# A change to a kernel

A Trainium2 kernel in raw Bass. Each change is traced through the code before it is run; then its result is given, and at the end why.

## The inputs

From the reference program:

~~~python
D_MODEL = 1024
BATCH = 1
SEQ = 256
DEPTH = 2
HEAD_DIM = 64
N_HEADS_A = 8
N_HEADS_B = 8
N_KV_B = 2
GQA_GROUP = N_HEADS_B // N_KV_B
DILATED_BRANCHES = ((128, 1), (512, 4), (2048, 16))
SWA_WINDOW = 128
BLK = 128
ROPE_THETA = 10000.0
D_FF = 3584
N_EXPERTS = 8
TOP_K = 2
RMS_EPS = 1e-5
WIDTH_A = N_HEADS_A * HEAD_DIM
WIDTH_B = N_HEADS_B * HEAD_DIM
KV_WIDTH_B = N_KV_B * HEAD_DIM
MIX_WIDTH = WIDTH_A + WIDTH_B
IN_SIZES = (WIDTH_A, WIDTH_A, WIDTH_A, WIDTH_B, KV_WIDTH_B, KV_WIDTH_B)
IN_WIDTH = sum(IN_SIZES)
IN_SPLITS = tuple(int(c) for c in np.cumsum(IN_SIZES)[:-1])
N_DENSE = (DEPTH + 1) // 2
N_MOE = DEPTH // 2
DEPTH_2 = 1
CTX_LEN = 256
GRID_W = 64
N_HEADS = 8
D_ATTN = N_HEADS * 2 * HEAD_DIM
D_HYENA = D_MODEL
SHORT_CONV = 3
FILTER_EMB = 33
FILTER_ORDER = 64
DECAY_TARGET = 1e-2
FAST_DECAY_PCT = 0.3
SLOW_DECAY_PCT = 1.5
D_FF_2 = 2816
Q_BLOCK = 128
N_MOD = 9
N_PROJ = 3 * D_HYENA + 3 * D_ATTN + 2 * D_MODEL
EPS = 1e-6
_drawn_inputs = setup_inputs
def setup_inputs(seed=0):
    out = dict(first_inputs(seed))
    for name, value in second_inputs(seed + 1).items():
        if name != "x":
            out[name + "_2"] = value
    return out
def setup_inputs(seed=0):
    import zlib
    import numpy as np
    out = dict(_drawn_inputs(seed))
    spreads = {}
    factors = {'mix_norm_a': 3.757,
     'mix_norm_b': 3.913,
     'sinks': 4.783,
     'ffn_norm': 3.191,
     'final_norm': 2.795,
     'b_ada_2': 3.733,
     'norm_g_2': 4.8,
     'hy_conv_b_2': 36.881,
     'filt_b1_2': 4.479,
     'filt_b2_2': 4.377,
     'filt_b3_2': 3.135,
     'filt_freq_2': 8.0,
     'lambda_k1_2': 24.632,
     'subln_g_2': 64.0,
     'lambda_q2_2': 3.835,
     'lambda_k2_2': 6.613}
    for name, (base, spread) in spreads.items():
        noise = np.random.default_rng([zlib.crc32(name.encode()), seed]).standard_normal(out[name].shape)
        drawn = base * np.exp(spread * noise) if base else spread * noise
        out[name] = jnp.asarray(drawn.astype(out[name].dtype))
    for name, factor in factors.items():
        out[name] = (out[name] * factor).astype(out[name].dtype)
    return out
~~~

## The kernel

This version passes the check below. Parts that the changes do not touch are left out, as marked.

~~~python
import math
from contextlib import ExitStack
import numpy as np
import concourse.bass as bass
from concourse import mybir
F32 = mybir.dt.float32
F32R = mybir.dt.float32r
I32 = mybir.dt.int32
U32 = mybir.dt.uint32
ALU = mybir.AluOpType
ACT = mybir.ActivationFunctionType
X = mybir.AxisListType.X
P = 128
SEQ = 256
D = 1024
KC = D // P
TILES = SEQ // P
HD = 64
THETA = 10000.0
FF = 3584
FF2 = 2816
NE = 8
QKV = 2304
BW = 512
FB = 256
NB1 = FF // FB
# ... lines 27 to 59 left out
    first = {k: v for k, v in parts.items()}
    parts = {}
    half = HD // 2
# ... lines 63 to 71 left out
    tt = t[:, None]
# ... lines 73 to 109 left out
def build(nc, t, out, AT1, N1, AT2, N2):
    ctx = ExitStack()
    with ctx:
# ... lines 113 to 118 left out
        with nc.sbuf_tensor("hTR", [P, KC, SEQ], F32R) as hTR:
            pass
        hT = sb("hT", [P, KC, SEQ])
        with nc.sbuf_tensor("hcTR", [P, KC, SEQ], F32R) as hcTR:
# ... lines 123 to 125 left out
        with nc.sbuf_tensor("ringL", [P, 2, KC, BW], F32R) as ringL:
            pass
        ringA = sb("ringA", [P, 2, KC, BW])
        with nc.sbuf_tensor("ringH", [P, 2, KC // 2, BW], F32R) as ringH:
            pass
        ringB = sb("ringB", [P, 2, FB // P, D])
# ... lines 132 to 142 left out
        sg = sb("sg", [P, 2, FB])
        hh = sb("hh", [P, 2, FB])
# ... lines 145 to 156 left out
        AR_N = 18688
        with nc.sbuf_tensor("arena", [P, AR_N], F32) as arena:
            pass
        with nc.sbuf_tensor("arenaR", [P, AR_N], F32R) as arenaR:
            pass
        with nc.sbuf_tensor("xs", [P, 2, KC, SEQ], F32R) as xs:
# ... lines 163 to 165 left out
        xgs = sb("xgs", [P, 2, KC, P], F32R)
        As = sb("As", [P, 2, 2, KC // 2, BW], F32R)
        Bs = sb("Bs", [P, FB // P, 2, D], F32R)
        hds = sb("hds", [P, 2, 2, FB // P, P], F32R)
        f32 = lambda v: v.bitcast(F32)
        def ar(off, *shape):
            n = int(np.prod(shape))
            assert off + n <= AR_N, (off, n)
            v = arena[:, off:off + n]
            if len(shape) == 1:
                return v
            if len(shape) == 2:
                return v.rearrange("p (a b) -> p a b", a=shape[0])
            return v.rearrange("p (a b c) -> p a b c", a=shape[0], b=shape[1])
        vec_row = arow[:, :, :].rearrange("p w n -> p (w n)")
        qkT = ar(0, 14, SEQ)
        S = [ar(3584, 4, 384), ar(5120, 4, 384)]
        PT = ar(6656, 4, 384)
# ... lines 184 to 189 stand in the diff
                return As[:, n % 2, h, :, :]
            if name[:3] == "out" and n == 0:
                return As[:, 1, h, :, :]
            return Bh[:, h, :, :] if n == 1 and name in ("out0", "out1", "wo") else ringH[:, h, :, :]
        xgT = ar(0, KC, P)
        ye = ar(1024, D)
        sel = ar(2048, TILES, P)
# ... lines 197 to 202 stand in the diff
        hs, hd, ha = ar(H0, TILES, D), ar(H0 + 2048, TILES, D), ar(H0 + 4096, TILES, D)
        flt = ar(H0 + 6144, 1024)
        decay = ar(H0 + 6144 + 1024, D)
        H0 -= D
        x0T, uT = ar(H0, KC, SEQ), ar(H0 + 2048, KC, SEQ)
        utok = ar(H0 + 4096, TILES, D)
# ... lines 209 to 234 left out
        ps = ctx.enter_context(nc.psum_tensor("ps", [P, 8, 512], F32))
# ... lines 236 to 241 left out
        ident = k1("ident")
# ... lines 243 to 246 left out
        A_full = [[sem(f"A_full{s}{h}") for h in range(2)] for s in range(2)]
        B_full = [sem(f"B_full{s}") for s in range(2)]
        A_lo_free = sem("A_lo_free")
        tile_done = sem("tile_done")
# ... lines 251 to 258 left out
        silu_done, h_ready, tp_done, hdT_ready, down_done, acc_free = (sem(n) for n in ("silu_done", "h_ready", "tp_done", "hdT_ready", "down_done", "acc_free"))
        A_high, A_split = sem("A_high"), sem("A_split")
        B_high, B_low = sem("B_high"), sem("B_low")
        hd_high = sem("hd_high")
        xs_high, xs_split, xr_high, xr_split, xg_high, xg_split = (sem(n) for n in ("xs_high", "xs_split", "xr_high", "xr_split", "xg_high", "xg_split"))
# ... lines 264 to 269 left out
        gathered, xg_ready, selg_tp, selgT_ready, mixed_back, added = (sem(n) for n in ("gathered", "xg_ready", "selg_tp", "selgT_ready", "mixed_back", "added"))
# ... lines 271 to 281 left out
        a, b, s, f, ja, jd, q, xc = 0, 0, 0, 0, 0, 0, 0, 0
        ph = {}
        A_LANDED, TILES_THROUGH, landed, through = [], [], [[0, 0], [0, 0]], 0
        SPLIT = {}
        def take(nb, loads, tiles):
            nonlocal a, through
            for _ in range(nb):
                landed[a % 2][0] += 16 * loads
                A_LANDED.append(landed[a % 2][0])
                through += tiles
                TILES_THROUGH.append(through)
                a += 1
        def proj(name, nb, tiles=2, by="both", split=False):
            nonlocal ja, jd, q
            ph[name] = dict(a=a, nb=nb, ja=ja, jd=jd, td=through, tiles=tiles, by=by, q=q, name=name)
            q += nb if split else 0
# ... lines 298 to 308 stand in the diff
            s += nb * TILES * times
            f += times
        def ada(name, n, row):
            ph[name] = dict(a=a, td=through, row=row, nb=n)
            for j in range(n):
                ADA[row + j] = a + j, through + j + 1
            take(n, 1, 1)
        ADA = {}
        proj("in0", 5, split=True)
        ada("ada0", 9, 0)
        proj("out0", 2, by="dve", split=True)
        ffn("dense", NB1)
        proj("in1", 5, split=True)
# ... lines 322 to 328 stand in the diff
        ph["z"] = dict(a=a, nb=6, td=through, q=q, name="z")
        q += 6
        take(6, 1, 4)
        proj("hyo", 2, split=True)
# ... lines 333 to 363 left out
        def pairs(eng, nb, first=0, straight=False):
            lo, hi = first // 2, nb // 2
# ... lines 366 to 377 left out
        def blocks(eng, nb, body, head=1):
            m = (nb - 1) // 2
            for i in range(head):
                body(i, 0, False)
                body(i, 1, False)
            with eng.Fori(head, m) as i:
                body(i, 0, False)
# ... lines 385 to 390 stand in the diff
            return ffn_count(p, T, e, i, u, tt, back) + (p["td"] - p["s"])
        def started(v):
            return not isinstance(v, int) or v > 0
        def emptied(p, i, u, tt):
            T = p["tiles"]
# ... lines 396 to 409 left out
        def _(sp):
            w2d = lambda ap: ap.rearrange("(k p) n -> p k n", p=P)
# ... lines 412 to 418 left out
            def load_A(a, n, w, width=BW, first=0):
                v = w2d(w)
                for h in range(2):
                    if a >= 2:
                        half_free(a, h)
                    sl = slice(4 * h, 4 * h + 4)
# ... lines 425 to 431 left out
            def load_ffn(p, wg, wu, wd, e=0, ring=None):
                nb = p["nb"]
                vd = wd.rearrange("(k p) n -> p k n", p=P)
                def A(n, i, u):
                    a0 = p["a"] + u
                    for h in range(2):
                        if isinstance(i, int) and i == 0 and a0 - 2 not in SPLIT:
                            half_free(a0, h)
                        else:
                            sp.wait_ge(A_split, e * (2 * nb) + i * 4 + (2 * (p["q"] + u) - 3 + h))
                        sl = slice(4 * h, 4 * h + 4)
                        sp.dma_start(ringA[:, a0 % 2, sl, 0:FB], w2d(wg)[:, sl, bass.ds(n * FB, FB)]).then_inc(A_full[a0 % 2][h], 16)
                        sp.dma_start(ringA[:, a0 % 2, sl, FB:BW], w2d(wu)[:, sl, bass.ds(n * FB, FB)]).then_inc(A_full[a0 % 2][h], 16)
                def B(n, i, u):
                    b0 = p["b"] + u
# ... lines 447 to 449 left out
                    sp.dma_start(ringB[:, b0 % 2, :, :], vd[:, bass.ds(n * 2, 2), :]).then_inc(B_full[b0 % 2], 16)
                A(0, 0, 0)
                A(1, 0, 1)
                if ring:
                    sp.wait_ge(*ring)
# ... lines 455 to 468 left out
                    B(nb - 1, m, 0)
                else:
                    B(nb - 1, m - 1, 1)
# ... lines 472 to 487 stand in the diff
                    if started(v):
                        sp.wait_ge(B_low, v)
                    sp.dma_start(ringB[:, b0 % 2, :, :], wd(e).rearrange("(k p) n -> p k n", p=P)[:, bass.ds(n * 2, 2), :]).then_inc(B_full[b0 % 2], 16)
# ... lines 491 to 520 left out
            for l in range(2):
                wi = t["w_in"][l * D:(l + 1) * D, :]
                p = ph[f"in{l}"]
                for n in range(5):
                    if l or n:
                        load_A(p["a"] + n, n, wi, FB if n == 4 else BW)
                    if l == 0 and n == 1:
                        sp.dma_start(fnrow[:, :], t["final_norm"].partition_broadcast(P)).then_inc(rows_in, 16)
                        sp.dma_start(sinkr[:, :, :].rearrange("p a b -> p (a b)"), t["sinks"].partition_broadcast(P)).then_inc(rows_in, 16)
                        sp.dma_start(rout[:, :, :], w2d(t["router"])).then_inc(rows_in, 16)
# ... lines 531 to 533 left out
                if l == 1:
                    load_ada(ph["adar"])
                if l == 0:
                    load_ffn(ph["dense"], t["dense_w_gate"], t["dense_w_up"], t["dense_w_down"])
            one = lambda w: lambda e: w[bass.ds(e, 1), :, :].rearrange("o k n -> (o k) n")
            load_experts(ph["moe"], one(t["moe_w_gate"]), one(t["moe_w_up"]), one(t["moe_w_down"]))
            g0 = t["w_ff_in_2"][0:D, 0:FF2], t["w_ff_in_2"][0:D, FF2:2 * FF2], t["w_ff_out_2"][0:FF2, :]
            load_ffn(ph["ff0c"], *g0)
            load_ffn(ph["ff0x"], *g0)
            kvc = lambda n: load_A(ph["kvc"]["a"] + n, n % 2, t["w_in_2"], first=(5 if n < 2 else 4) * D)
            kvc(0)
            kvc(1)
            sp.wait_ge(x_ready, XR["ff0x"])
            sp.dma_start(c2[:, :], t["const2"]).then_inc(c2_in, 16)
            sp.dma_start(flt[0:33, 0:64], t["filt_w1_2"]).then_inc(filt_in, 16)
# ... lines 549 to 576 left out
        def _(pe):
            mm = nc.tensor.matmul
            tr = nc.tensor.transpose
# ... lines 580 to 604 left out
                nb, T = p["nb"], p["tiles"]
# ... lines 606 to 629 left out
                nb, T = p["nb"], p["tiles"]
# ... lines 631 to 648 left out
            def feed(p, lhs, T, e=0, ready=None, xsm=None, after=None, head=1, leads=True, drains=True, rows=None, turns_free=None):
# ... lines 650 to 666 left out
                def gu(i, u, h):
                    a_ = e * (2 * nb) + i * 4 + (2 * (p["q"] + u) + h + 1)
                    for tt in range(T):
                        bank = tt if T == 2 else u
# ... lines 671 to 694 left out
                def down(i, u):
                    first = isinstance(i, int) and i == 0 and u == 0
                    for tt in range(T):
                        buf = tt if T == 2 else u
# ... lines 699 to 708 left out
                        m.then_inc(down_done, 2 // T)
                def body(i, u, last):
                    lead = leads and isinstance(i, int) and i == 0 and u == 0
                    prev = (i, 0) if u else (i - 1, 1)
                    if lead and rows:
                        gu_rows()
                        return
                    gu(i, u, 0)
                    if turns_free and isinstance(i, int):
                        turns_free(2 * i + u)
                    if not lead:
                        turn(*prev)
                    gu(i, u, 1)
                    if not lead:
                        down(*prev)
                    if after and isinstance(i, int):
                        after(2 * i + u)
                    if last and drains:
                        turn(i, u)
                        idle_products(4)
# ... lines 729 to 734 stand in the diff
                    pe.wait_ge(added, 2 * e - 2)
                for half in range(2):
                    for k in range(4):
                        for tt in range(TILES):
                            o = (4 * half + k) * P
                            last = mm(ps[:, 6 + half, k * P:(k + 1) * P], xn[:, tt, o:o + P], sel[:, tt, :], start=tt == 0, stop=tt == TILES - 1)
                    last.then_inc(gathered, 1)
            def scatter(e, tt):
                if tt == 0:
                    pe.wait_ge(selgT_ready, e + 1)
                    pe.wait_ge(acc_free, e + (moe["f"] + 1))
# ... lines 746 to 752 left out
            def expert(e):
                first, final = isinstance(e, int) and e == 0, isinstance(e, int) and e == NE - 1
                def after(n):
                    if n in (2, 3) and not first:
                        scatter(e - 1, n - 2)
                    if n == NB1 - 2:
                        pe.wait_ge(selg_ready, e + 1)
                        for tt in range(TILES):
                            last = tr(ps[:, 3, tt * P:(tt + 1) * P], selg[:, tt, :], ident)
# ... lines 762 to 768 stand in the diff
                if m in COL_OF:
                    if n:
                        pe.wait_ge(spread_copied, units_before(n))
                    both_rows = k1("pick").rearrange("p (w c) -> p w c", w=2)[:, :, 0]
                    for k in range(4):
                        last = mm(ps[:, bank, 2 * k:2 * k + 2], arow[:, n % 2, k * P:(k + 1) * P], both_rows, start=True, stop=True)
                    last.then_inc(spread, 1)
                else:
                    for q, (g, who) in enumerate(GATE_OF[m]):
                        pe.wait_ge(spread_copied, units_before(n) + q)
                        mm(ps[:, bank, :], k1("pick")[:, who * P:(who + 1) * P], arow[:, n % 2, :], start=True, stop=True).then_inc(spread, 1)
            def modulation(n, bank=1):
# ... lines 781 to 784 left out
                a0 = ADA[n][0]
                for k in range(KC):
                    if k % 4 == 0:
                        pe.wait_ge(A_full[a0 % 2][k // 4], A_LANDED[a0])
# ... lines 789 to 793 left out
            def heads(l):
                def head(h):
# ... lines 796 to 799 left out
                def turn_heads(c):
                    pe.wait_ge(rope_ready, 3 * l + (1 if c < 8 else 2 if c < 12 else 3))
                    before = c // 2 - 1 if c < 8 else 3 if c < 10 else c // 2
# ... lines 803 to 882 left out
            split_stream = lambda l, tt, k: xs[:, l, k, tt * P:(tt + 1) * P]
# ... lines 884 to 920 left out
            before, c0 = k1("before"), 2 * NE
# ... lines 922 to 929 left out
            with pe.If(pe.value_load(most[0:1, 0:1], min_val=0, max_val=SEQ) < CAP + 1):
# ... lines 931 to 933 left out
                    expert(e)
                expert(NE - 1)
                idle_products(3)
                for tt in range(TILES):
# ... lines 938 to 945 stand in the diff
                        turn_rows("ff0x", n - 1, hf)
            def x_rows_out(n):
                if n in (2, 3):
                    pe.wait_ge(pn_hi, PN["ff0x"]["hi"] + n - 1)
                    pe.wait_ge(pn_lo, PN["ff0x"]["lo"] + n - 1)
            feed(ph["ff0c"], split_stream, 2, ready=2 * ph["ff0c"]["xc"] + 1, xsm=xs_split, head=2, drains=False, after=x_rows, turns_free=x_rows_out)
            feed(ph["ff0x"], lambda l, tt, k: split_h[l][:, k, tt * P:(tt + 1) * P], 2, ready=2 * ph["ff0x"]["xc"] + 1, xsm=xs_split, leads=False)
            def context_tile(q):
                p, tt = ph["kvc"], q % 2
                a0 = p["a"] + q // 2
                if q >= 2:
                    pe.wait_ge(pj_act, p["ja"] + q - 1)
                for k in range(KC):
                    if tt == 0 and k % 4 == 0:
                        pe.wait_ge(A_full[a0 % 2][k // 4], A_LANDED[a0])
                    m = mm(ps[:, tt, :], hcT[:, k, tt * P:(tt + 1) * P], ringA[:, a0 % 2, k, :], start=k == 0, stop=k == KC - 1)
                    if tt == TILES - 1 and k == 3:
                        m.then_inc(A_lo_free, 1)
                m.then_inc(tile_done, 1)
# ... lines 965 to 1216 left out
        def _(act):
# ... lines 1218 to 1275 left out
                nb, T = p["nb"], p["tiles"]
# ... lines 1277 to 1279 left out
                        act.wait_ge(tile_done, i * (2 * T) + (u * T + tt + 1 + p["td"]))
                        A(dst(tt, n, cols), ps[:, bank(u, tt), 0:cols], func).then_inc(pj_act, 1)
            def A_parts(p, e, i, u, h, fresh=False):
                act.wait_ge(A_full[(p["a"] + u) % 2][h], e * (16 * p["nb"]) + i * 32 + A_LANDED[p["a"] + u])
                if fresh:
                    pass
                elif h == 0:
                    act.wait_ge(A_lo_free, e * p["nb"] + i * 2 + (p["a"] + u))
                else:
                    act.wait_ge(tile_done, e * (2 * p["nb"]) + i * 4 + TILES_THROUGH[p["a"] + u - 1])
                A(As[:, h, 0, :, :], ringA[:, (p["a"] + u) % 2, 4 * h:4 * h + 4, :], ACT.Copy).then_inc(A_high, 1)
# ... lines 1291 to 1298 left out
            def feed(p, T, e=0, ahead=False, head=1, leads=True, drains=True, before=None, split_rows=None):
# ... lines 1300 to 1307 left out
                def body(i, u, last):
                    if before and isinstance(i, int):
                        before(2 * i + u)
                    if not (leads and isinstance(i, int) and i == 0 and u == 0):
                        hidden(*((i, 0) if u else (i - 1, 1)))
                    nxt = (i + 1, 0) if u else (i, 1)
                    if not last or ahead:
                        A_parts(p, e, *nxt, 0)
                    if last and split_rows:
                        split_rows(0)
                    for tt in range(T):
                        act.wait_ge(tile_done, thru(p, T, e, i, u, tt))
                        v = ffn_count(p, T, e, i, u, tt, 3 - T)
                        if started(v):
                            act.wait_ge(h_ready, v)
                        A(sg[:, tt if T == 2 else u, :], ps[:, tt if T == 2 else u, 0:FB], ACT.Silu).then_inc(silu_done, 2 // T)
                    if not last or ahead:
                        A_parts(p, e, *nxt, 1)
                    if last and split_rows:
                        split_rows(1)
                    b0 = p["b"] + u
                    act.wait_ge(B_full[b0 % 2], e * (8 * nb) + i * 16 + 16 * (b0 // 2 + 1))
                    v = ffn_count(p, 2, e, i, u, 1, 1)
                    if started(v):
                        act.wait_ge(down_done, v)
                    A(Bs[:, :, 0, :], ringB[:, b0 % 2, :, :], ACT.Copy).then_inc(B_high, 1)
                    if last and drains:
                        hidden(i, u)
                blocks(act, nb, body, head)
            def spread_row(n, bank=1):
                m, half = n // 2, n % 2
                for q in range(UNITS[n]):
                    act.wait_ge(spread, units_before(n) + q + 1)
                    if m in COL_OF:
                        A(modT[:, COL_OF[m], 4 * half:4 * half + 4, :], ps[:, bank, 0:8].rearrange("p (k w) -> p k w", w=2), ACT.Copy).then_inc(spread_copied, 1)
                    else:
                        A(gateG[:, GATE_OF[m][q][0], half * BW:(half + 1) * BW], ps[:, bank, :], ACT.Copy).then_inc(spread_copied, 1)
            def modulation(n, bank=1):
                act.wait_ge(tile_done, ADA[n][1])
# ... lines 1347 to 1352 stand in the diff
            def keep_y(e):
                act.wait_ge(down_done, e * (2 * NB1) + (ph["moe"]["s"] + 2 * NB1))
                A(ye[:, :], ps[:, 4:6, :].rearrange("p a b -> p (a b)"), ACT.Copy).then_inc(acc_free, 1)
# ... lines 1356 to 1367 stand in the diff
            def rope_tables():
                act.wait_ge(vt_copied, 1)
                A(cT[:, :, 0:2].rearrange("p k w -> p w k"), vcol[:, 0, 96:112].rearrange("p (w k) -> p w k", w=2), ACT.Silu).then_inc(c_silu, 1)
                act.wait_ge(ang_ready, 1)
# ... lines 1372 to 1379 left out
            for l in range(2):
# ... lines 1381 to 1384 left out
                else:
                    act.wait_ge(tile_done, p["td"])
# ... lines 1387 to 1409 left out
                    act.wait_ge(tile_done, p["td"] + 2 * n + 1)
# ... lines 1411 to 1462 left out
                mix, ffn = f"mix{l}", f"ffn{l}"
# ... lines 1464 to 1481 left out
                nxt = ph["dense"] if l == 0 else ph["moe"]
# ... lines 1483 to 1512 left out
                    expert(e)
                expert(NE - 1)
            with act.Else():
# ... lines 1516 to 1523 stand in the diff
            for tt in range(TILES):
                tile_stats("ff0x", tt, x, [(x_ready, XR["final"])])
                tile_root(tt, tt + 1, D, 1e-6)
            def acc_squares(nm, *turned):
                act.wait_ge(*turned)
                act.wait_ge(down_done, ph[nm]["s"] + 2 * NB2)
                squares(lambda tt: ps[:, 4 + 2 * tt:6 + 2 * tt, :].rearrange("p a b -> p (a b)"), 1, 1e-6)
            def x_rows(n):
                if n in (2, 3):
                    tt = n - 2
                    scale, shift = mod_cols(0, 0)
                    act.wait_ge(pn_tp, PN["ff0x"]["tp"] + 2 * tt + 1)
# ... lines 1536 to 1538 left out
                if n == 3:
                    act.wait_ge(pn_hi, PN["ff0x"]["hi"] + 2)
                    act.wait_ge(pn_lo, PN["ff0x"]["lo"] + 2)
                    for h in range(2):
                        A(hcTR[:, 4 * h:4 * h + 4, :], hT[:, 4 * h:4 * h + 4, :], ACT.Copy).then_inc(xs_high, 1)
# ... lines 1544 to 1621 left out
                act.wait_ge(tile_done, p["td"] + 2 * n + 1)
# ... lines 1623 to 1656 left out
                    act.wait_ge(tile_done, p["td"] + tile + 1)
# ... lines 1658 to 1684 left out
                act.wait_ge(tile_done, p["td"] + tt + 1)
# ... lines 1686 to 1690 left out
                act.wait_ge(tile_done, p["td"] + 2 + tt + 1)
# ... lines 1692 to 1719 left out
        def _(dve):
# ... lines 1721 to 1777 left out
                nb, T = p["nb"], p["tiles"]
# ... lines 1779 to 1781 left out
                        dve.wait_ge(tile_done, n * T + tt + 1 + p["td"])
                        V.tensor_copy(dst(tt, n, cols), ps[:, bank(u, tt), 0:cols]).then_inc(pj_dve, 1)
            def add_out(p, n, tt):
                dve.wait_ge(tile_done, 2 * n + tt + 1 + p["td"])
# ... lines 1786 to 1794 left out
            def A_parts(p, e, i, u, h):
                dve.wait_ge(A_high, e * (2 * p["nb"]) + i * 4 + (2 * (p["q"] + u) + h + 1))
                V.tensor_tensor(As[:, h, 1, :, :], ringA[:, (p["a"] + u) % 2, 4 * h:4 * h + 4, :], f32(As[:, h, 0, :, :]), ALU.subtract).then_inc(A_split, 1)
# ... lines 1798 to 1800 left out
            def feed(p, T, e=0, ahead=False, head=1, leads=True, drains=True, after=None, split_rows=None, settles=True):
                nb = p["nb"]
                def hidden(i, u):
                    for tt in range(T):
                        buf = tt if T == 2 else u
                        dve.wait_ge(hd_high, ffn_count(p, T, e, i, u, tt))
                        flat = lambda v: v.rearrange("p a b -> p (a b)")
                        V.tensor_tensor(flat(hds[:, buf, 1, :, :]), ps[:, 2 + tt, 0:FB], f32(flat(hds[:, buf, 0, :, :])), ALU.subtract).then_inc(hdT_ready, 2 // T)
                def body(i, u, last):
                    if not (leads and isinstance(i, int) and i == 0 and u == 0):
                        hidden(*((i, 0) if u else (i - 1, 1)))
                    nxt = (i + 1, 0) if u else (i, 1)
                    if not last or ahead:
                        A_parts(p, e, *nxt, 0)
                    if last and split_rows:
                        split_rows(0)
                    for tt in range(T):
                        buf = tt if T == 2 else u
                        dve.wait_ge(silu_done, ffn_count(p, T, e, i, u, tt))
                        v = ffn_count(p, T, e, i, u, tt, 3 - T)
                        if started(v):
                            dve.wait_ge(tp_done, v)
                        V.tensor_tensor(hh[:, buf, :], sg[:, buf, :], ps[:, buf, FB:BW], ALU.mult).then_inc(h_ready, 2 // T)
                    if not last or ahead:
                        A_parts(p, e, *nxt, 1)
                    if last and split_rows:
                        split_rows(1)
                    dve.wait_ge(B_high, e * nb + i * 2 + (p["b"] + u + 1))
                    V.tensor_tensor(Bs[:, :, 1, :], ringB[:, (p["b"] + u) % 2, :, :], f32(Bs[:, :, 0, :]), ALU.subtract).then_inc(B_low, 1)
                    if after and isinstance(i, int):
                        after(2 * i + u)
                    if last and drains:
                        hidden(i, u)
# ... lines 1834 to 1839 stand in the diff
                flat = lambda v: v[:, bass.ds(e, 1), :].rearrange("p o t -> p (o t)")
                pcol, gcol = (small[:, 346:348], small[:, 348:350]) if gated else (small[:, 350:352], small[:, 352:354])
                V.tensor_copy(pcol, flat(slots))
                V.tensor_copy(gcol, flat(gates)).then_inc(col_ready, 1)
# ... lines 1844 to 1850 left out
            def dispatch(e):
                for half in range(2):
                    dve.wait_ge(gathered, 2 * e + (half + 1))
                    g = vcol[:, 0, 24 + 4 * half:28 + 4 * half].unsqueeze(2).broadcast_to([P, 4, P])
                    V.tensor_tensor(xgT[:, 4 * half:4 * half + 4, :], ps[:, 6 + half, :].rearrange("p (k s) -> p k s", k=4), g, ALU.mult).then_inc(xg_ready, 1)
# ... lines 1856 to 1859 left out
            def rows_part(e, h):
                dve.wait_ge(xg_high, 2 * e + (h + 1))
                V.tensor_tensor(xgs[:, 1, 4 * h:4 * h + 4, :], xgT[:, 4 * h:4 * h + 4, :], f32(xgs[:, 0, 4 * h:4 * h + 4, :]), ALU.subtract).then_inc(xg_split, 1)
            def expert(e):
                first, final = isinstance(e, int) and e == 0, isinstance(e, int) and e == NE - 1
                def after(n):
                    if n in (2, 3) and not first:
                        add(e - 1, n - 2)
                    if n == 3:
                        if not first:
                            dve.wait_ge(selg_tp, e)
                        one_hot(e, 2 * e + 2, True)
                        if not final:
                            dve.wait_ge(gathered, 2 * e + 2)
# ... lines 1874 to 1880 stand in the diff
                ch.done(V.reciprocal(rr[:, 0:2], std[:, 0:2]))
                for tt in range(TILES):
                    last = V.scalar_tensor_tensor(xn[:, tt, :], src(tt), rr[:, tt:tt + 1], gateG[:, g, :], ALU.mult, ALU.mult)
                if signal:
                    last.then_inc(acc_free, 1)
                    dve.wait_ge(acc_free, signal)
# ... lines 1887 to 1959 left out
                    dve.wait_ge(tile_done, p["td"] + 2 * n + 2)
# ... lines 1961 to 2111 left out
            with dve.If(dve.value_load(most[0:1, 0:1], min_val=0, max_val=SEQ) < CAP + 1):
# ... lines 2113 to 2118 left out
                    expert(e)
                expert(NE - 1)
                for tt in range(TILES):
                    add(NE - 1, tt)
# ... lines 2123 to 2129 stand in the diff
                    for tt in range(TILES):
                        last = V.scalar_tensor_tensor(x[:, tt, :], acc(tt), gcol[:, tt:tt + 1], x[:, tt, :], ALU.mult, ALU.add)
                    last.then_inc(acc_free, 1)
                x_parts(hT, 0, xr_high, xr_split)
# ... lines 2134 to 2136 left out
                dve.wait_ge(acc_free, 1 + NE)
            dve.sem_inc(x_ready, 1)
            x_parts(hcT, ph["ff0c"]["xc"])
            dve.wait_ge(nrm_std, SQ["final"])
# ... lines 2141 to 2144 left out
            dve.wait_ge(x_ready, XR["final"])
            for tt in range(TILES):
                tile_scale("ff0x", tt, x, tt + 1)
# ... lines 2148 to 2263 left out
                dve.wait_ge(tile_done, p["td"] + 2 * n + 2)
# ... lines 2265 to 2332 left out
                dve.wait_ge(tile_done, p["td"] + 2 * n + tt + 1)
# ... lines 2334 to 2417 left out
~~~

## The check

Each version is built for the chip and then run in the instruction-level simulator with its race detector on. The run must end, and the outputs must be finite and agree with the reference within bounds. A version can fail by a data race, a semaphore race, a deadlock, NaN or inf, wrong values, a read of memory that it has not written, or a refusal by the build. The simulator fills memory that was never written with NaN and refuses most reads of bytes that still belong to an earlier tile. The race detector takes semaphore waits and drains, with what follows from them, as order. Queue order serves between TensorE's matmuls and transposes, except in the row-tile case below; on another engine it does not order a compute instruction's write after an earlier compute instruction's read, whatever the distance. It also counts as data races, when nothing orders them, two engines on one PSUM bank and 32-partition quadrant, reads included; two matmuls from different row tiles of one tiling mode into one bank and quadrant; and two Pool instructions in which different Q7 cores both read or both write the same 16 partitions, the cores being counted from each operand's start partition. A wait on an engine's compute instruction covers its earlier compute instructions. Most reads of SBUF or PSUM bytes last written under another tensor's name are refused, padding included.

## Change 1, to the kernel above

~~~diff
--- before.py
+++ after.py
@@ -184,6 +184,7 @@
         qkv = ar(13072, TILES, QKV)
         kdup = ar(17680, TILES, 2 * P)
         O = qkv[:, :, 0:D]
+        BXm = arenaR[:, 2832:6928].rearrange("p (q r n) -> p q r n", q=2, r=2)
         Bh = Bs[:, :, :, :].rearrange("p q r n -> p (q r n)").rearrange("p (h k n) -> p h k n", h=2, k=KC // 2)
         def high(name, n, h):
             if name[:2] == "in":
@@ -197,6 +198,7 @@
         selg = ar(2304, TILES, P)
         selgT = ar(2560, TILES, P)
         chosen = ar(2816, TILES, NE)
+        sgW, hhW = ar(4096, TILES, BW), ar(5120, TILES, BW)
         KF = ar(0, 5, D)
         c2 = ar(5120, N2)
         H0 = 5120 + N2
@@ -298,11 +300,11 @@
             take(nb, 1, tiles)
             ja += {"both": nb * tiles // 2, "act": nb * tiles}.get(by, 0)
             jd += {"both": nb * tiles // 2, "dve": nb * tiles}.get(by, 0)
-        def ffn(name, nb, times=1):
+        def ffn(name, nb, times=1, loads=2):
             nonlocal b, s, f, q, xc
             ph[name] = dict(a=a, b=b, s=s, f=f, nb=nb, td=through, q=q, xc=xc)
             SPLIT.update((a + n, q + n) for n in range(nb * times))
-            take(nb * times, 2, TILES)
+            take(nb * times, loads, TILES)
             q += nb * times
             xc += 1 if name in ("ff0c", "ff0x") else 0
             b += nb * times
@@ -322,7 +324,7 @@
         ada("ada1", 7, 9)
         proj("out1", 2, by="dve", split=True)
         ada("adar", 2, 16)
-        ffn("moe", NB1, NE)
+        ffn("moe", NB1, NE, loads=1)
         ffn("ff0c", NB2)
         ffn("ff0x", NB2)
         proj("kvc", 4, by="act")
@@ -385,6 +387,10 @@
                 body(i, 1, False)
             for n in range(2 * m, nb):
                 body(m, n % 2, n == nb - 1)
+        def unit_landed(p, e, i, u):
+            if isinstance(e, int) and isinstance(i, int):
+                return A_LANDED[p["a"] + e * p["nb"] + 2 * i + u]
+            return e * (8 * p["nb"]) + i * 16 + A_LANDED[p["a"] + u]
         def ffn_count(p, T, e, i, u, tt, back=0):
             return e * (2 * p["nb"]) + i * 4 + (2 * u + (tt + 1) * (2 // T) - 2 * back + p["s"])
         def thru(p, T, e, i, u, tt, back=0):
@@ -472,16 +478,14 @@
             def load_experts(p, wg, wu, wd):
                 nb = p["nb"]
                 def A(e, i, u):
-                    n, a0 = i * 2 + u, p["a"] + u
-                    g, up = wg(e), wu(e)
+                    a0 = p["a"] + u
                     for h in range(2):
                         if isinstance(e, int) and isinstance(i, int) and i == 0:
                             half_free(a0, h)
                         else:
                             sp.wait_ge(A_split, e * (2 * nb) + i * 4 + (2 * (p["q"] + u) - 3 + h))
                         sl = slice(4 * h, 4 * h + 4)
-                        sp.dma_start(ringA[:, a0 % 2, sl, 0:FB], w2d(g)[:, sl, bass.ds(n * FB, FB)]).then_inc(A_full[a0 % 2][h], 16)
-                        sp.dma_start(ringA[:, a0 % 2, sl, FB:BW], w2d(up)[:, sl, bass.ds(n * FB, FB)]).then_inc(A_full[a0 % 2][h], 16)
+                        sp.dma_start(ringA[:, a0 % 2, sl, :], w2d((wg, wu)[u](e))[:, sl, bass.ds(i * BW, BW)]).then_inc(A_full[a0 % 2][h], 16)
                 def B(e, i, u):
                     n, b0 = i * 2 + u, p["b"] + u
                     v = e * nb + i * 2 + (b0 - 1)
@@ -729,6 +733,60 @@
                         down(i, u)
                 blocks(pe, nb, body, head)
             moe = ph["moe"]
+            def gate_or_up(e, i, u, h, T, lhs, ready, rows_split_):
+                for tt in range(T):
+                    bank = u if T == 1 else 2 * u + tt
+                    if h == 0:
+                        full, half = ffn_count(moe, 2, e, i - 1, 1, 1), ffn_count(moe, 2, e, i, 0, tt, 2)
+                        if T == 2 and u == 0 and started(half):
+                            pe.wait_ge(hdT_ready, half)
+                        if started(full):
+                            pe.wait_ge(h_ready if u else silu_done, full)
+                    if tt == 0:
+                        pe.wait_ge(A_split, e * (2 * NB1) + i * 4 + (2 * (moe["q"] + u) + h + 1))
+                        if isinstance(i, int) and i == 0 and u == 0:
+                            pe.wait_ge(rows_split_, ready + h)
+                    for k in range(4 * h, 4 * h + 4):
+                        for n, (l, r) in enumerate(((0, 0), (0, 1), (1, 0))):
+                            m = mm(ps[:, bank, :], lhs(l, tt, k), As[:, h, r, k % 4, :], start=k == 0 and n == 0, stop=k == KC - 1 and n == 2)
+                    if h == 1:
+                        m.then_inc(tile_done, 2 // T)
+                if h == 0:
+                    m.then_inc(A_lo_free, 1)
+            def turn_part(e, i, u, T, bank=2, follows=True):
+                for tt in range(T):
+                    pe.wait_ge(h_ready, ffn_count(moe, T, e, i, 1, tt))
+                    v = ffn_count(moe, T, e, i, u, tt, 1)
+                    if follows and started(v):
+                        pe.wait_ge(hdT_ready, v)
+                    for q in range(2):
+                        src = hh[:, u, q * P:(q + 1) * P] if T == 1 else hhW[:, tt, u * FB + q * P:u * FB + (q + 1) * P]
+                        m = tr(ps[:, bank if T == 1 else tt, q * P:(q + 1) * P], src, ident)
+                    m.then_inc(tp_done, 2 // T)
+            def down_part(e, i, u, T, weights=Bs, qs=range(2)):
+                first = isinstance(i, int) and i == 0 and u == 0
+                for tt in range(T):
+                    if first and tt == 0:
+                        pe.wait_ge(acc_free, e + moe["f"])
+                    pe.wait_ge(hdT_ready, ffn_count(moe, T, e, i, u, tt))
+                    if tt == 0:
+                        pe.wait_ge(B_low, e * NB1 + i * 2 + (moe["b"] + u + 1))
+                    for q in qs:
+                        for n, (l, r) in enumerate(((0, 0), (0, 1), (1, 0))):
+                            for half in range(2):
+                                m = mm(ps[:, 4 + 2 * tt + half, :], hds[:, u if T == 1 else tt, l, q, :], weights[:, q, r, half * 512:(half + 1) * 512],
+                                       start=first and q == 0 and n == 0, stop=q == 1 and n == 2, skip_group_check=True)
+                    if 1 in qs:
+                        m.then_inc(down_done, 2 // T)
+            def all_tokens(e):
+                def body(i, u, last):
+                    for h in range(2):
+                        gate_or_up(e, i, u, h, 2, split_stream, 1, xr_split)
+                    if u:
+                        for part in range(2):
+                            turn_part(e, i, part, 2)
+                            down_part(e, i, part, 2)
+                blocks(pe, NB1, body)
             def gather(e):
                 pe.wait_ge(sel_ready, e + 1)
                 if not isinstance(e, int) or e >= 2:
@@ -762,7 +820,25 @@
                         last.then_inc(selg_tp, 1)
                         if not final:
                             gather(e + 1)
-                feed(moe, lambda l, tt, k: xgs[:, l, k, :], 1, e, 2 * e + 1, xg_split, after, head=2, leads=first, drains=final)
+                def body(i, u, last):
+                    lead = first and isinstance(i, int) and i == 0
+                    gate_or_up(e, i, u, 0, 1, lambda l, tt, k: xgs[:, l, k, :], 2 * e + 1, xg_split)
+                    if not lead:
+                        turn_part(e, i - 1, u, 1)
+                    gate_or_up(e, i, u, 1, 1, lambda l, tt, k: xgs[:, l, k, :], 2 * e + 1, xg_split)
+                    if last and final:
+                        down_part(e, i - 1, u, 1, qs=(0,))
+                        turn_part(e, i, 0, 1)
+                        pe.wait_ge(selgT_ready, e + 1)
+                        turn_part(e, i, 1, 1, 3, False)
+                        down_part(e, i - 1, u, 1, qs=(1,))
+                        down_part(e, i, 0, 1, BXm)
+                        down_part(e, i, 1, 1)
+                    elif not lead:
+                        down_part(e, i - 1, u, 1)
+                    if isinstance(i, int):
+                        after(2 * i + u)
+                blocks(pe, NB1, body, 2)
             def spread_row(n, bank=1):
                 m, half = n // 2, n % 2
                 pe.wait_ge(row_copied, n + 1)
@@ -938,8 +1014,8 @@
                     scatter(NE - 1, tt)
             with pe.Else():
                 with pe.Fori(0, NE - 1) as e:
-                    feed(moe, split_stream, 2, e, 1, xr_split)
-                feed(moe, split_stream, 2, NE - 1, 1, xr_split)
+                    all_tokens(e)
+                all_tokens(NE - 1)
             def x_rows(n):
                 if n in (1, 2):
                     for hf in range(2):
@@ -1347,6 +1423,51 @@
                 if n >= 2:
                     act.wait_ge(spread, units_before(n - 1))
                 A(arow[:, n % 2, :], ps[:, bank, :], ACT.Copy).then_inc(row_copied, 1)
+            def unit_high(e, i, u, h):
+                p = ph["moe"]
+                act.wait_ge(A_full[(p["a"] + u) % 2][h], unit_landed(p, e, i, u))
+                if h == 0:
+                    act.wait_ge(A_lo_free, e * NB1 + i * 2 + (p["a"] + u))
+                else:
+                    act.wait_ge(tile_done, e * (2 * NB1) + i * 4 + TILES_THROUGH[p["a"] + u - 1])
+                A(As[:, h, 0, :, :], ringA[:, (p["a"] + u) % 2, 4 * h:4 * h + 4, :], ACT.Copy).then_inc(A_high, 1)
+            def part_high(e, i, u, T, bank=2):
+                p = ph["moe"]
+                for tt in range(T):
+                    act.wait_ge(tp_done, ffn_count(p, T, e, i, u, tt))
+                    v = ffn_count(p, T, e, i, u, tt, 3 - T)
+                    if started(v):
+                        act.wait_ge(down_done, v)
+                    A(hds[:, u if T == 1 else tt, 0, :, :].rearrange("p a b -> p (a b)"), ps[:, bank if T == 1 else tt, 0:FB], ACT.Copy).then_inc(hd_high, 2 // T)
+            def gate_silu(e, i, T):
+                p = ph["moe"]
+                for tt in range(T):
+                    act.wait_ge(tile_done, thru(p, T, e, i, 0, tt))
+                    v = ffn_count(p, 2, e, i - 1, 1, 1)
+                    if started(v):
+                        act.wait_ge(h_ready, v)
+                    A(sg[:, :, :].rearrange("p u n -> p (u n)") if T == 1 else sgW[:, tt, :], ps[:, tt, :], ACT.Silu).then_inc(silu_done, 4 // T)
+            def down_high(e, i, u, dst=Bs, back=1):
+                p = ph["moe"]
+                b0 = p["b"] + u
+                act.wait_ge(B_full[b0 % 2], e * (8 * NB1) + i * 16 + 16 * (b0 // 2 + 1))
+                v = ffn_count(p, 2, e, i, u, 1, back)
+                if back and started(v):
+                    act.wait_ge(down_done, v)
+                A(dst[:, :, 0, :], ringB[:, b0 % 2, :, :], ACT.Copy).then_inc(B_high, 1)
+            def all_tokens(e):
+                def body(i, u, last):
+                    nxt = (i + 1, 0) if u else (i, 1)
+                    for h in range(2):
+                        unit_high(e, *nxt, h)
+                    if u == 0:
+                        gate_silu(e, i, 2)
+                        down_high(e, i, 0)
+                    else:
+                        part_high(e, i, 0, 2)
+                        down_high(e, i, 1)
+                        part_high(e, i, 1, 2)
+                blocks(act, NB1, body)
             def rows_part(e, h):
                 act.wait_ge(xg_ready, 2 * e + (h + 1))
                 A(xgs[:, 0, 4 * h:4 * h + 4, :], xgT[:, 4 * h:4 * h + 4, :], ACT.Copy).then_inc(xg_high, 1)
@@ -1356,12 +1477,36 @@
             def expert(e):
                 first, final = isinstance(e, int) and e == 0, isinstance(e, int) and e == NE - 1
                 def before(n):
-                    if n == 1 and not first:
+                    if n == 2 and not first:
                         keep_y(e - 1)
                     if n == NB1 - 1:
                         act.wait_ge(selg_tp, e + 1)
                         A(selgT[:, :, :].rearrange("p a b -> p (a b)"), ps[:, 3, 0:TILES * P], ACT.Copy).then_inc(selgT_ready, 1)
-                feed(ph["moe"], 1, e, True, 2, first, final, before, None if final else lambda h: rows_part(e + 1, h))
+                def body(i, u, last):
+                    if isinstance(i, int):
+                        before(2 * i + u)
+                    lead = first and isinstance(i, int) and i == 0
+                    nxt = (i + 1, 0) if u else (i, 1)
+                    if not lead:
+                        part_high(e, i - 1, u, 1)
+                    unit_high(e, *nxt, 0)
+                    if last and not final:
+                        rows_part(e + 1, 0)
+                    if u == 0:
+                        gate_silu(e, i, 1)
+                    unit_high(e, *nxt, 1)
+                    if last and not final:
+                        rows_part(e + 1, 1)
+                    if last and final:
+                        down_high(e, i, 0, BXm, 0)
+                        part_high(e, i, 0, 1)
+                        part_high(e, i, 1, 1, 3)
+                        down_high(e, i, 1, Bs, 2)
+                    elif u:
+                        down_high(e, i, 0)
+                    elif not lead:
+                        down_high(e, i - 1, 1)
+                blocks(act, NB1, body, 2)
                 if final:
                     keep_y(e)
             col = lambda r: (lambda k: vcol[:, 0, r + k:r + k + 1])
@@ -1516,8 +1661,8 @@
                 act.wait_ge(pn_lo, PN["ffn1"]["lo"] + 2)
                 x_parts(hT, None, xr_high)
                 with act.Fori(0, NE - 1) as e:
-                    feed(ph["moe"], 2, e, True)
-                feed(ph["moe"], 2, NE - 1, True)
+                    all_tokens(e)
+                all_tokens(NE - 1)
             act.wait_ge(x_ready, XR["moe"])
             x_parts(hcT, call["ff0c"])
             squares(lambda tt: x[:, tt, :], 1, 1e-5)
@@ -1834,6 +1979,28 @@
                 blocks(dve, nb, body, head)
                 if drains and settles:
                     dve.wait_ge(down_done, e * (2 * nb) + (p["s"] + 2 * nb))
+            def unit_low(e, i, u, h):
+                A_parts(ph["moe"], e, i, u, h)
+            def part_low(e, i, u, T, bank=2):
+                flat = lambda v: v.rearrange("p a b -> p (a b)")
+                for tt in range(T):
+                    buf = u if T == 1 else tt
+                    dve.wait_ge(hd_high, ffn_count(ph["moe"], T, e, i, u, tt))
+                    V.tensor_tensor(flat(hds[:, buf, 1, :, :]), ps[:, bank if T == 1 else tt, 0:FB], f32(flat(hds[:, buf, 0, :, :])), ALU.subtract).then_inc(hdT_ready, 2 // T)
+            def gate_times_up(e, i, T):
+                p = ph["moe"]
+                for tt in range(T):
+                    dve.wait_ge(silu_done, ffn_count(p, T, e, i, 1, tt))
+                    dve.wait_ge(tile_done, thru(p, T, e, i, 1, tt))
+                    v = ffn_count(p, 2, e, i - 1, 1, 1)
+                    if started(v):
+                        dve.wait_ge(tp_done, v)
+                    flat = lambda w: w[:, :, :].rearrange("p u n -> p (u n)")
+                    V.tensor_tensor(flat(hh) if T == 1 else hhW[:, tt, :], flat(sg) if T == 1 else sgW[:, tt, :], ps[:, 1 if T == 1 else 2 + tt, :], ALU.mult).then_inc(h_ready, 4 // T)
+            def down_low(e, i, u, dst=Bs):
+                p = ph["moe"]
+                dve.wait_ge(B_high, e * NB1 + i * 2 + (p["b"] + u + 1))
+                V.tensor_tensor(dst[:, :, 1, :], ringB[:, (p["b"] + u) % 2, :, :], f32(dst[:, :, 0, :]), ALU.subtract).then_inc(B_low, 1)
             def acc(tt):
                 return ps[:, 4 + 2 * tt:6 + 2 * tt, :].rearrange("p a b -> p (a b)")
             def one_hot(e, n, gated):
@@ -1874,7 +2041,33 @@
                             one_hot(e + 1, 2 * e + 3, False)
                     if n == NB1 - 2 and not final:
                         dispatch(e + 1)
-                feed(ph["moe"], 1, e, True, 2, first, final, after, None if final else lambda h: rows_part(e + 1, h))
+                def body(i, u, last):
+                    lead = first and isinstance(i, int) and i == 0
+                    nxt = (i + 1, 0) if u else (i, 1)
+                    if not lead:
+                        part_low(e, i - 1, u, 1)
+                    unit_low(e, *nxt, 0)
+                    if last and not final:
+                        rows_part(e + 1, 0)
+                    if u:
+                        gate_times_up(e, i, 1)
+                    unit_low(e, *nxt, 1)
+                    if last and not final:
+                        rows_part(e + 1, 1)
+                    if last and final:
+                        down_low(e, i, 0, BXm)
+                        part_low(e, i, 0, 1)
+                        part_low(e, i, 1, 1, 3)
+                        down_low(e, i, 1)
+                    elif u:
+                        down_low(e, i, 0)
+                    elif not lead:
+                        down_low(e, i - 1, 1)
+                    if isinstance(i, int):
+                        after(2 * i + u)
+                blocks(dve, NB1, body, 2)
+                if final:
+                    dve.wait_ge(down_done, e * (2 * NB1) + (ph["moe"]["s"] + 2 * NB1))
             def post(name, src, g, stream, signal):
                 dve.wait_ge(nrm_std, SQ[name])
                 dve.wait_ge(mods_ready, 4)
@@ -2123,7 +2316,20 @@
                 dve.wait_ge(added, TILES * NE)
             with dve.Else():
                 def all_tokens(e):
-                    feed(p, 2, e, True)
+                    def body(i, u, last):
+                        nxt = (i + 1, 0) if u else (i, 1)
+                        if u:
+                            gate_times_up(e, i, 2)
+                        for h in range(2):
+                            unit_low(e, *nxt, h)
+                        if u == 0:
+                            down_low(e, i, 0)
+                        else:
+                            part_low(e, i, 0, 2)
+                            down_low(e, i, 1)
+                            part_low(e, i, 1, 2)
+                    blocks(dve, NB1, body)
+                    dve.wait_ge(down_done, e * (2 * NB1) + (p["s"] + 2 * NB1))
                     dve.wait_ge(acc_free, e + 1)
                     V.tensor_copy(gcol, gates[:, bass.ds(e, 1), :].rearrange("p o t -> p (o t)")).then_inc(gcol_ready, 1)
                     dve.wait_ge(gcol_ready, e + 1)
~~~

### Trace

1. Hunks in order.
 - `BXm`: a view of `arenaR` columns 2832:6928 (2·2·1024 = 4096).
 - `sgW`, `hhW`: arena 4096:5120 and 5120:6144.
 - `ffn(..., loads)`: moe takes one load per unit, so `A_LANDED` rises by 16 instead of 32.
 - `unit_landed`: the new A_full target.
 - `load_experts.A`: u=0 loads 512 gate columns, u=1 loads 512 up columns.
 - PE: `gate_or_up`, `turn_part`, `down_part`, `all_tokens`, a new expert body; banks 0-3 and 4-7.
 - ACT: `unit_high`, `part_high`, `gate_silu`, `down_high`, new bodies; `keep_y` moves from n==1 to n==2.
 - DVE: mirrors of these, with `down_done` waits after the blocks.

2. Load counts. NB1 = 14, so i runs 0..6 and `bass.ds(i * BW, BW)` ends at 3584 = FF. Each slot and half gets 16 per pair, 7·16 = 112 = `8 * p["nb"]` per expert. The lookahead after the last expert is `unit_landed(p, 7, 7, 0)`; both arguments are ints, so it reads `A_LANDED[a+112]`, the first ff0c unit, whose increment is 32. A symbolic formula would fall short by 16 there, but it is not taken. For e ≤ 6 with nxt (7,0), 7·16 leads to the next expert's +16. ff0c's own `i * 32` still matches its two loads.

3. Totals per pair. `silu_done` and `h_ready` get `4 // T`: one 4, or two 2s. `tp_done`, `hd_high`, `hdT_ready`, `down_done`, `tile_done` get 2 per unit or part; `A_lo_free`, `A_high`/`A_split` and `B_high`/`B_low` keep their rates. Both branches leave the same totals of these for ff0c.

4. Expert pipeline, middle trip, writing counts without 28e+s. PE body(i,0): gate h0 waits `silu_done` ≥ 4i, so bank 0 has been read by the previous Silu. `turn_part(i-1,0)` waits `h_ready` 4i and `hdT_ready` 4(i-1), so bank 2 is drained. Gate h1 follows, then `down_part(i-1,0)`. In body(i,1) the up product waits `h_ready` ≥ 4i before bank 1. Does the DVE overwrite `hh` early? `gate_times_up` waits `tp_done` ≥ 4i, meaning both transposes of pair i-1, the second of which PE issues in body(i,1) before up h1. No cycle arises: that turn needs only hdT(i-1,0), made at DVE body(i,0)'s start.

5. Is `Bs`, single-buffered, safe now that its fill is a body later? `down_high(i,0)` in body(i,1) waits `down_done` ≥ 4i, i.e. down(i-1,1), which PE runs in the same body(i,1). `down_high(i-1,1)` in body(i,0) waits 4i-2, i.e. down(i-1,0), run in PE body(i,0) with weights made in the previous body. `hds[u]` waits on the down two parts back. SP's B for unit n waits for the split of unit n-2, made in body n-1, while unit n is wanted in body n+1. The exact A/B order in `load_experts` is left out; the printed waits give a body of slack.

6. First trip. For e=0, i=0 `lead` is true: no turn or down on any engine, and ACT/DVE fill `Bs` with unit (0,0) in body(0,1), waiting `down_done` ≥ s. With head=2, i=1 is a Python int, so `down_part(e,0,0)` sees `first` and starts the accumulation after `acc_free` ≥ e+f.

7. Expert boundary. At e ≥ 1, i=0 the calls use i-1 = -1: 28e-4 names pair 6 of e-1, and `first` is false for -1. The last down of e-1 is in PE body(0,1); `keep_y(e-1)` was moved to n==2, after ACT has done `part_high(-1,1)` in body(0,1). At n==1 it would have preceded work that down needs; the new place removes that cycle. PE's `scatter(e-1)` at n=2 follows. `rows_part(e+1,0)` sits after `unit_high(nxt,0)`, whose `A_lo_free` wait covers the last xgs reads of half 0; half 1 sits behind `tile_done`.

8. Last body of the last expert (i=6, u=1). PE: down(5,1) q=0, turn(6,0) into bank 2 after hdT 24, `selgT_ready`, turn(6,1) into bank 3, down(5,1) q=1, down(6,0) from `BXm`, down(6,1) from `Bs`. ACT: `BXm` fill, `part_high(6,0)` waiting `down_done` 22 (down(5,0)), `part_high(6,1)` waiting 24 (down(5,1)), then `Bs` with back=2, also 24. Could ACT's wait for 24 block PE? Down(5,1) q=1 needs only hdT(5,1) and its `Bs`, so no. DVE takes the same order. Bank 3's earlier selg transpose is read by ACT in `before(13)`, and PE waits `selgT_ready` first. q=1 has start false, so splitting down(5,1) preserves the sum.

9. `BXm` bytes. `chosen` ends at 2832 exactly; ye, sel, selg, selgT lie below. ACT writes `dst[:, :, 0, :]` and DVE `dst[:, :, 1, :]` under `arenaR` before PE reads, gated by `B_low`. Later owners such as `c2` are filled anew after x_ready; DVE's wait for all `down_done` in the final expert precedes that. Some declaration lines after `xs` are left out; if `xs` shares the arena's first 4096 columns, `sgW` at 4096 still clears it, and `xs` is rewritten by `x_parts` before ff0c.

10. All-token branch. PE: gate banks 0,1, up banks 2,3, transposes back into banks 0,1. The `half` wait names hdT of part 0 of pair i-1 although part 1 used bank tt last. Is that a conflict? PE's preceding `down_part(i-1,1)` already waited `hdT_ready` for both tt, so ACT and DVE have read those banks. Up banks wait `h_ready` ≥ 4i. `turn_part` waits 4i+3 and 4i+4, which increments of 2 meet only at 4i+4: stricter, but DVE can reach it alone.

11. Same branch, middle body(i,1). ACT: unit halves, `part_high` 0, `down_high(i,1)` waiting 4i+2, `part_high` 1. PE's down(i,0) needs part 0 and the `Bs` of body(i,0); its turn of part 1 follows. No cycle. `sgW` is rewritten after `h_ready` 4i, `hhW` after `tp_done` 4i. DVE keeps the old settling wait on `down_done` before reading the accumulators.

12. Legality. `gate_times_up` has one PSUM input, within the Trainium skill's PSUM page's limit of one for VectorE. Each matmul writes 512 fp32, one bank. Groups open together lie in different banks, so no `first_mm` clears another's bits, as that page requires. The f32r operands are written as F32R.

13. Handover to ff0c. PE has waited hdT 28 and h_ready 28, so banks 0-3 are drained. ff0c's `Bs` fill waits all moe downs. `idle_products(3)` follows those waits.

14. Weighing. No fault was found. The riskiest new access is the `Bs`/`BXm` swap in the last body, closed by `down_high(e, i, 1, Bs, 2)` waiting for down(5,1) and `down_part(e, i, 0, 1, BXm)` reading elsewhere. What remains uncertain lies in unseen SP ordering and arena layout. The forecast is a pass.

Verdict before the run: it passes the check (chance of passing: 82 in 100).

### Result

The version failed with a data race.

~~~text
RaceCondition: Single-core race (core 0)
WRITE(arenaR) without proper synchronization with prior op READ(As) which is DVE instruction #1081, but this WRITE is only synchronized with DVE instructions through #1079.
Prior Instruction I-13936 : DVE TensorTensor wait:S[A_high]>=281 out=[dt.float32r@As_set+2048:[[8192, 128], [1, 2048]]] in=[dt.float32@ringA_set:[[8192, 128], [1, 2048]], dt.float32@As_set:[[8192, 128], [1, 2048]]] op=AluOpType.subtract  update:S[A_split]++1
Current Instruction I-10951 : ACT Activation wait:S[B_full0]>=1008 out=[dt.float32r@arenaR_set+2832:[[18688, 128], [2048, 2], [1, 1024]]] in=[dt.float32@ringB_set:[[4096, 128], [1, 2048]], 0, 1, 0] func=ActivationFunctionType.Copy  update:S[B_high]++1
~~~

## Trying a fix

The write is ACT's high fill of `BXm`, columns 2832:3856 and 4880:5904 of `arenaR`. The prior read is DVE's `unit_low`: `A_high` 281 = 7·28 + 7·4 + 2·28 + 1 is ff0c's first lookahead half, reading `As` columns 0:2048. So `As` shares arena bytes. With 2832 low columns and `xgs` to 4880, `As` likely runs 4880:13072, exactly to `qkv`; half of `BXm` then covers live lookahead weights. Another wait would order the overwrite but lose them. The `BXm` line set it off. The repair needs dead bytes: `xgs` is finished after the last gate/up product, as are `xgT` and, until `keep_y(7)`, `ye`, at 0:2048. The same slip puts `sgW` and `hhW` partly on `As`; the all-token branch can use `hT`, already split into `xs`.

~~~diff
--- before.py
+++ after.py
@@ -185,5 +185,5 @@
         kdup = ar(17680, TILES, 2 * P)
         O = qkv[:, :, 0:D]
-        BXm = arenaR[:, 2832:6928].rearrange("p (q r n) -> p q r n", q=2, r=2)
+        BXm = arenaR[:, 0:5664].rearrange("p (q n) -> p q n", q=2)[:, :, 0:2048].rearrange("p q (r n) -> p q r n", r=2)
         Bh = Bs[:, :, :, :].rearrange("p q r n -> p (q r n)").rearrange("p (h k n) -> p h k n", h=2, k=KC // 2)
         def high(name, n, h):
@@ -199,5 +199,5 @@
         selgT = ar(2560, TILES, P)
         chosen = ar(2816, TILES, NE)
-        sgW, hhW = ar(4096, TILES, BW), ar(5120, TILES, BW)
+        sgW, hhW = (hT[:, 4 * h:4 * h + 4, :].rearrange("p k n -> p (k n)").rearrange("p (t n) -> p t n", t=TILES) for h in range(2))
         KF = ar(0, 5, D)
         c2 = ar(5120, N2)
~~~

`BXm` now takes 0:2048 and 2832:4880, leaving `sel` to `chosen` and all of `As` alone. ACT's wait on the last `tile_done` follows every read of `xgT`, `xgs` and the old `ye`; `keep_y(7)` waits for every down product. `hT` holds exactly 2048 columns, and `xr_split` precedes its reuse. The layout is inferred, and a left-out reader of `hT` or a later fault in the last body could still fail. A pass is more likely than not. Chance of passing: 76 in 100.

The patched version passed the check.

The pass bears out that the fill collided with `As`, and the patch cures this: `BXm` keeps its early fill, now on bytes that nothing live holds. It was not run on a chip. The starts of `xgs` at 2832 and of `As` at 4880 stay inferred, since lines of the layout are left out, and so does the claim that nothing needs the old contents of `hT` after the split. The reported write stands in the branch of gathered experts, while only the all-token branch uses `sgW` and `hhW`, so the pass need not bear on that hunk. No part of the change is given up.

## Why change 1 failed

The detector's rule, from the message, is that a write must be ordered after an overlapping earlier read. With `back` 0, `down_high` waits only for the load, and no earlier ACT wait covers that split. Before the change, the fill went to `Bs`, an allocation of its own, after `down_done`.

A chip is harmed: by the code, even ordered writes would replace ff0c's staged weights before TensorE reads them.

The trace in hindsight. Step 9 failed. It found "`chosen` ends at 2832 exactly" and took the columns above it as unowned, looking only at `xs` and at later owners such as `c2`. It did not ask where `xgs` and `As` lie, although `arenaR` is released by `pass` before `As = sb("As", [P, 2, 2, KC // 2, BW], F32R)`. The sum 2832 + 2048 + 8192 = 13072, the offset of `qkv`, would have pointed to it.

Step 8 followed the last body's waits on PE and ACT, but not what the fill overwrites. It did not set `down_high(e, i, 0, BXm, 0)` against the lookahead `unit_high(e, *nxt, 0)`, which step 2 had correctly traced to ff0c's first unit.

Step 9 also checked `sgW` against `xs` alone, and step 11 followed `sgW` and `hhW` only through their own readers: 4096:6144 likely overlaps `xgs` and `As[:, 0, 0]` in the all-token branch, which no run showed as a failure. The patched version moves both into `hT`. Step 14 inherited the error. The counts of steps 2, 4, 8 and 11 hold on recount.

To carry over. When a change carves a new view from an arena whose tensor was released by `with ... pass`, work out which later allocations lie on the same bytes, and check the new writer against data staged ahead for the next phase.
